# A change to a kernel

A Trainium2 kernel in Tile. Each change is traced through the code before it is run; then its result is given, and at the end why.

## The inputs

From the reference program:

~~~python
D_MODEL = 1024
BATCH = 1
SEQ = 1024
DEPTH = 2
DEC_BATCH = 8
DEC_SEQ = 4
PAST_LEN = 8192
PAGE_SIZE = 128
N_META = 16
N_EVEN = (DEPTH + 1) // 2
N_ODD = DEPTH // 2
D_SSM = D_MODEL // 2
SSM_GROUP = 16
N_SSM_GROUPS = D_SSM // SSM_GROUP
SSM_STATE = 64
D_SCONV = D_MODEL - D_SSM
SCONV_W = 3
D_IN_EVEN = D_SSM + 3 * D_SCONV
D_CONF = D_MODEL
CONF_W = 31
D_FF = ((8 * D_MODEL // 3 + 127) // 128) * 128
FFN_W = 3
EPS = 1e-6
kernel_name = 'hybrid_s5_shortconv_conformer_convffn_step'
_first_inputs = setup_inputs
_narrow_inputs = setup_inputs
~~~

The reference program's inputs, by name, type and shape:

~~~text
x_prompt: float32 [1, 1024, 1024]
x_sample: float32 [8, 4, 1024]
state_ssm_re: float32 [1, 8, 32, 64]
state_ssm_im: float32 [1, 8, 32, 64]
state_sconv: float32 [1, 8, 2, 512]
state_cconv: float32 [1, 8, 30, 1024]
state_ffn: float32 [2, 8, 2, 2816]
meta_tokens: float32 [16, 1024]
norm_mix: float32 [2, 1024]
norm_ffn: float32 [2, 1024]
norm_final: float32 [1024]
w_in_even: float32 [1, 1024, 2048]
ssm_lam_re: float32 [1, 32, 64]
ssm_lam_im: float32 [1, 32, 64]
ssm_log_dt: float32 [1, 32]
ssm_b_re: float32 [1, 32, 64, 16]
ssm_b_im: float32 [1, 32, 64, 16]
ssm_c_re: float32 [1, 32, 16, 64]
ssm_c_im: float32 [1, 32, 16, 64]
ssm_d: float32 [1, 512]
w_glu: float32 [1, 512, 512]
b_glu: float32 [1, 512]
w_sconv: float32 [1, 3, 512]
w_out_even: float32 [1, 1024, 1024]
w_conf_pw1: float32 [1, 1024, 2048]
b_conf_pw1: float32 [1, 2048]
w_conf_dw: float32 [1, 31, 1024]
conf_ln_g: float32 [1, 1024]
conf_ln_b: float32 [1, 1024]
w_conf_pw2: float32 [1, 1024, 1024]
b_conf_pw2: float32 [1, 1024]
w_ffn_up: float32 [2, 1024, 5632]
w_ffn_conv: float32 [2, 3, 2816]
w_ffn_down: float32 [2, 2816, 1024]
~~~

## The kernel

This version passes the check below.

~~~python
import math
from contextlib import ExitStack
import numpy as np
import concourse.bacc as bacc
import concourse.bass as bass
import concourse.tile as tile
from concourse import mybir
from concourse.bass_utils import run_bass_kernel_spmd
from concourse.masks import make_identity
F32 = mybir.dt.float32
F32R = mybir.dt.float32r
AF = mybir.ActivationFunctionType
ALU = mybir.AluOpType
PSUM = bass.MemoryType.PSUM
DRAM = bass.MemoryType.DRAM
P = 128
D = 1024
KT = D // P
NP_ = 1040
NS = 8
DS = 4
T = NP_ + NS * DS
HT = T // 2
HP1 = NP_ - HT
BLK = ((0, 272), (272, 264))
BOTH = (0, 1)
FF = 2816
FT = FF // P
Q = 8
NC = NP_ // Q
G = 32
GP = G // 2
ST = 64
SI = 16
UC = NC + 2 * NS
YC = NC + NS
APAD = 2 + NP_ + NS * 6
EPS = 1e-6
PI = math.pi
W31 = 30
MUL, ADD, SUB = ALU.mult, ALU.add, ALU.subtract
SPLIT0, SPLIT1 = 5, 5
NSLOT = 65
def build(nc, tc, ctx, a):
    sm = ctx.enter_context(tc.tile_pool(name="sm", bufs=1))
    sl = ctx.enter_context(tc.tile_pool(name="sl", bufs=1))
    wp = ctx.enter_context(tc.tile_pool(name="wp", bufs=3))
    ps = ctx.enter_context(tc.tile_pool(name="ps", bufs=8, space=PSUM))
    dr = ctx.enter_context(tc.tile_pool(name="dr", bufs=1, space=DRAM))
    V, A, PL, PE, SY = nc.vector, nc.scalar, nc.gpsimd, nc.tensor, nc.sync
    def slot(name, shape=None, dt=F32):
        shape = shape or [P, HT]
        assert math.prod(shape[1:]) <= 576
        t = sl.tile([P, 576], dt, tag="s", name=name, bufs=NSLOT)
        v = t[:shape[0], :math.prod(shape[1:])]
        if len(shape) > 2:
            n = " ".join(f"d{i}" for i in range(len(shape) - 1))
            v = v.rearrange(f"p ({n}) -> p {n}", **{f"d{i}": shape[i + 1] for i in range(len(shape) - 2)})
        return v
    def big(name, shape):
        n = math.prod(shape[1:])
        t = sl.tile([P, Q * UC], F32, tag="b", name=name, bufs=4)
        v = t[:shape[0], :n]
        if len(shape) > 2:
            n = " ".join(f"d{i}" for i in range(len(shape) - 1))
            v = v.rearrange(f"p ({n}) -> p {n}", **{f"d{i}": shape[i + 1] for i in range(len(shape) - 2)})
        return v
    def small(name, shape):
        return sm.tile(shape, F32, tag=name, name=name)
    def bank(name):
        return ps.tile([P, 512], F32, tag="ps", name=name)
    def load(name, shape):
        t = small(name, shape)
        SY.dma_start(t, a[name])
        return t
    def tt(o, x, y, op, e=V):
        e.tensor_tensor(o, x, y, op=op)
    def bc_(ap, n, shape):
        return ap.unsqueeze(n).to_broadcast(shape)
    state = dict(n=0, cyc=(V, PL))
    def weight(name, idx):
        raw = wp.tile([P, 1024], F32, tag="raw", name="raw", bufs=2)
        SY.dma_start(raw, a[name][idx])
        h = wp.tile([P, 1024], F32R, tag="wh", name="wh", bufs=3)
        l = wp.tile([P, 1024], F32R, tag="wl", name="wl", bufs=3)
        A.activation(h, raw, AF.Copy)
        e = state["cyc"][state["n"] % len(state["cyc"])]
        state["n"] += 1
        tt(l, raw, h.bitcast(F32), SUB, e)
        return h, l
    def dense(pairs, halves=BOTH):
        banks = {(hf, b): bank("mm") for hf in halves for b in range(2)}
        n = len(pairs)
        for k, (wh, wl, x) in enumerate(pairs):
            for i in range(3):
                for hf in halves:
                    xx = x[hf][1 if i == 1 else 0]
                    for b, (t0, n_) in enumerate(BLK):
                        PE.matmul(banks[hf, b][:, :n_], wl if i == 2 else wh, xx[:, t0:t0 + n_],
                                  start=(k == 0 and i == 0), stop=(k == n - 1 and i == 2))
        return banks
    def wslice(w, k):
        return w[0][:, k * P:(k + 1) * P], w[1][:, k * P:(k + 1) * P]
    def full_k(w, xs, halves=BOTH):
        return dense([wslice(w, k) + (xs[k],) for k in range(KT)], halves)
    def split(src, name, scale=None, eng=V):
        h = slot(name + "h", dt=F32R)
        l = slot(name + "l", dt=F32R)
        if scale is None:
            A.activation(h, src, AF.Copy)
            tt(l, src, h.bitcast(F32), SUB, eng)
        else:
            A.activation(h, src, AF.Copy, scale=scale)
            V.scalar_tensor_tensor(l, src, scale, h.bitcast(F32), op0=MUL, op1=SUB)
        return h, l
    def evac(dst, banks, hf, rs):
        for b, (t0, n) in enumerate(BLK):
            tt(dst[:, t0:t0 + n], banks[hf, b][:, :n], rs[hf][:, t0:t0 + n], MUL)
    ident = small("ident", [P, P])
    make_identity(nc, ident)
    ones = small("ones", [P, P])
    PL.memset(ones, 1.0 / D)
    eps = small("eps", [P, 1])
    PL.memset(eps, EPS)
    hpi = small("hpi", [P, 1])
    PL.memset(hpi, PI / 2)
    gam = load("gam", [P, 5, KT])
    class Norm:
        def __init__(self):
            self.acc = {}
        def add(self, x, hf, eng=PL):
            sq = slot("sq")
            A.activation(sq, x, AF.Square)
            if hf not in self.acc:
                self.acc[hf] = sq
            else:
                tt(self.acc[hf], self.acc[hf], sq, ADD, eng)
        def rstd(self, hf):
            r = slot("rstd")
            for t0, n in BLK:
                b = bank("nrm")
                PE.matmul(b[:, :n], ones, self.acc[hf][:, t0:t0 + n], start=True, stop=True)
                A.activation(r[:, t0:t0 + n], b[:, :n], AF.Sqrt, bias=eps)
                V.reciprocal(r[:, t0:t0 + n], r[:, t0:t0 + n])
            return r
    w0 = weight("w_in", 0)
    xraw = []
    xs = []
    for k in range(KT):
        x = [slot("x"), slot("x")]
        for hf in BOTH:
            SY.dma_start(x[hf], a["x"][:, k, hf * HT:(hf + 1) * HT])
        xs.append([split(x[hf], "xn", gam[:, 0, k:k + 1]) for hf in BOTH])
        xraw.append(x)
    nm = Norm()
    for k in range(KT):
        for hf in BOTH:
            nm.add(xraw[k][hf], hf)
    rstd = [nm.rstd(hf) for hf in BOTH]
    pk = slot("pk", [P, 36, GP])
    npk = [0]
    def carve(n):
        npk[0] += n
        return pk[:, npk[0] - n:npk[0]]
    lpk = carve(3)
    SY.dma_start(lpk, a["lpk"])
    lre, lim, ldt = [lpk[:, i] for i in range(3)]
    bcb, bcc = slot("bcb", [P, 2, GP, SI]), slot("bcc", [P, 2, GP, SI])
    SY.dma_start(bcb, a["bc"][:, 0:2])
    SY.dma_start(bcc, a["bc"][:, 2:4])
    dmat = load("dmat", [32, GP])
    dmask = load("dmask", [32, SI])
    h0 = load("h0", [P, 2, GP, NS])
    dt, are, aim, mag, rho, kk, aab = [carve(1)[:, 0] for _ in range(7)]
    A.activation(dt, ldt, AF.Exp)
    tt(are, lre, dt, MUL)
    tt(aim, lim, dt, MUL)
    A.activation(mag, are, AF.Exp)
    A.activation(rho, are, AF.Exp, scale=float(Q))
    MAGIC = 12582912.0
    V.tensor_scalar(kk, aim, 1.0 / (2 * PI), MAGIC, op0=MUL, op1=ADD)
    V.tensor_scalar(kk, kk, MAGIC, None, op0=SUB)
    c1 = 6.28125
    c2 = float(np.float32(np.round((2 * PI - c1) * 2 ** 20) / 2 ** 20))
    c3 = 2 * PI - c1 - c2
    for c in (c1, c2, c3):
        V.scalar_tensor_tensor(aim, kk, -c, aim, op0=MUL, op1=ADD)
    V.tensor_scalar(aim, aim, 3.1415925, -3.1415925, op0=ALU.min, op1=ALU.max)
    V.scalar_tensor_tensor(aab, aim, -1.0, aim, op0=MUL, op1=ALU.max)
    cs = carve(2)
    A.activation(cs[:, 1], aim, AF.Sin)
    A.activation(cs[:, 0], aab, AF.Sin, bias=hpi, scale=-1.0)
    t1, t2 = carve(4), carve(4)
    pk2 = slot("pk2", [P, 36, GP])
    pw = [pk2[:, 0:9], pk2[:, 9:18]]
    npw = pk2[:, 18:27]
    e2s = slot("e2", [P, 8, 2, GP])
    V.memset(pw[0][:, 0], 1.0)
    V.memset(pw[1][:, 0], 0.0)
    tt(pw[0][:, 1], mag, cs[:, 0], MUL)
    tt(pw[1][:, 1], mag, cs[:, 1], MUL)
    for n in (1, 2, 4):
        br, bi = [bc_(pw[c][:, n], 1, [P, n, GP]) for c in range(2)]
        ar, ai = pw[0][:, 1:1 + n], pw[1][:, 1:1 + n]
        tt(t1[:, :n], ar, br, MUL)
        tt(t2[:, :n], ai, bi, MUL)
        tt(pw[0][:, 1 + n:1 + 2 * n], t1[:, :n], t2[:, :n], SUB)
        tt(t1[:, :n], ar, bi, MUL)
        tt(t2[:, :n], ai, br, MUL)
        tt(pw[1][:, 1 + n:1 + 2 * n], t1[:, :n], t2[:, :n], ADD)
    V.tensor_scalar(npw, pw[1], -1.0, None, op0=MUL)
    def csquare(o, i):
        tt(t1[:, 0:2], i, i, MUL)
        tt(t1[:, 2], t1[:, 0], t1[:, 1], SUB)
        V.scalar_tensor_tensor(t1[:, 3], i[:, 0], 2.0, i[:, 1], op0=MUL, op1=MUL)
        tt(t2[:, 0:2], t1[:, 2:4], t1[:, 2:4], MUL)
        tt(t2[:, 2], t2[:, 0], t2[:, 1], ADD)
        V.tensor_scalar(t2[:, 3], t2[:, 2], -0.5, 1.5, op0=MUL, op1=ADD)
        tt(o, t1[:, 2:4], bc_(t2[:, 3], 1, [P, 2, GP]), MUL)
    cs2, cs4 = carve(2), carve(2)
    csquare(cs2, cs)
    csquare(cs4, cs2)
    csquare(e2s[:, 0], cs4)
    for i in range(1, 8):
        csquare(e2s[:, i], e2s[:, i - 1])
    nre = carve(1)[:, 0]
    V.tensor_scalar(nre, pw[0][:, 1], 1.0, None, op0=SUB)
    nim = pw[1][:, 1]
    tt(t1[:, 0], lre, lre, MUL)
    tt(t1[:, 1], lim, lim, MUL)
    tt(t1[:, 0], t1[:, 0], t1[:, 1], ADD)
    V.reciprocal(t1[:, 0], t1[:, 0])
    ff = carve(2)
    tt(t1[:, 1], nre, lre, MUL)
    tt(t1[:, 2], nim, lim, MUL)
    tt(t1[:, 1], t1[:, 1], t1[:, 2], ADD)
    tt(ff[:, 0], t1[:, 1], t1[:, 0], MUL)
    tt(t1[:, 1], nim, lre, MUL)
    tt(t1[:, 2], nre, lim, MUL)
    tt(t1[:, 1], t1[:, 1], t1[:, 2], SUB)
    tt(ff[:, 1], t1[:, 1], t1[:, 0], MUL)
    bb, bt = slot("bb", [P, 2, GP, SI]), slot("bt", [P, 2, GP, SI])
    fr, fi = [bc_(ff[:, c], 2, [P, GP, SI]) for c in range(2)]
    tt(bt[:, 0], bcb[:, 0], fr, MUL)
    tt(bt[:, 1], bcb[:, 1], fi, MUL)
    tt(bb[:, 0], bt[:, 0], bt[:, 1], SUB)
    tt(bt[:, 0], bcb[:, 1], fr, MUL)
    tt(bt[:, 1], bcb[:, 0], fi, MUL)
    tt(bb[:, 1], bt[:, 0], bt[:, 1], ADD)
    bd = [slot("bd", [P, GP, 2 * SI]) for _ in range(2)]
    for c in range(2):
        PL.memset(bd[c], 0.0)
        for g2 in range(2):
            hp = slice(g2 * ST, (g2 + 1) * ST)
            V.tensor_copy(bd[c][hp, :, g2 * SI:(g2 + 1) * SI], bb[hp, c])
    dm = small("dm", [32, GP, SI])
    tt(dm, bc_(dmat, 2, [32, GP, SI]), bc_(dmask, 1, [32, GP, SI]), MUL)
    pst = small("pst", [P, 2, GP])
    sst = small("sst", [P, 2, GP, NS])
    def s5_const(q):
        g0 = 4 * q
        gs = slice(g0, g0 + 4)
        x1, x2 = slot("x1", [P, 4, 9, SI]), slot("x2", [P, 4, 9, SI])
        vb = [slot("vb", [P, 4, Q, SI]) for _ in range(2)]
        pr, pi = [bc_(pw[c][:, 0:8, gs].rearrange("p n g -> p g n"), 3, [P, 4, Q, SI]) for c in range(2)]
        br, bi = [bc_(bb[:, c, gs], 2, [P, 4, Q, SI]) for c in range(2)]
        y1, y2 = x1[:, :, 0:8], x2[:, :, 0:8]
        tt(y1, pr, br, MUL)
        tt(y2, pi, bi, MUL)
        tt(vb[0], y1, y2, SUB)
        tt(y1, pr, bi, MUL)
        tt(y2, pi, br, MUL)
        tt(vb[1], y1, y2, ADD)
        ws = [slot("ws", [P, 4, P]) for _ in range(2)]
        for c in range(2):
            b = bank("tr")
            for g in range(4):
                PE.transpose(b[:, g * P:(g + 1) * P], vb[c][:, g].rearrange("p r i -> p (r i)"), ident)
            A.activation(ws[c].rearrange("p g m -> p (g m)"), b, AF.Copy)
        oc = [slot("oc", [P, 4, 9, SI]) for _ in range(2)]
        pr, pi, ni = [bc_(t[:, :, gs].rearrange("p n g -> p g n"), 3, [P, 4, 9, SI]) for t in (pw[0], pw[1], npw)]
        cr, ci = [bc_(bcc[:, c, gs], 2, [P, 4, 9, SI]) for c in range(2)]
        tt(x1, pr, cr, MUL)
        tt(x2, pi, ci, MUL)
        tt(oc[0], x1, x2, SUB)
        tt(x1, pr, ci, MUL)
        tt(x2, ni, cr, MUL)
        tt(oc[1], x2, x1, SUB)
        kp = big("kp", [32, 4, 240])
        PL.memset(kp[:, :, 0:112], 0.0)
        b = bank("kt")
        for g in range(4):
            for c in range(2):
                PE.matmul(b[0:32, g * P:(g + 1) * P], bd[c][:, g0 + g],
                          oc[c][:, g, 0:8].rearrange("p n o -> p (n o)"), start=(c == 0), stop=(c == 1))
        V.tensor_copy(kp[:, :, 112:240], b[0:32].rearrange("p (g n) -> p g n", g=4))
        tt(kp[:, :, 112:128], kp[:, :, 112:128], dm[:, gs], ADD)
        tm = big("tm", [P, 8, P])
        for r in range(Q):
            for g2 in range(2):
                SY.dma_start(tm[r * SI:(r + 1) * SI, g2:8:2], kp[g2 * SI:(g2 + 1) * SI, :, SI * r:SI * r + P])
        et = [slot("et", [P, 4, NC]) for _ in range(2)]
        V.memset(et[0][:, :, 0:1], 1.0)
        V.memset(et[1][:, :, 0:1], 0.0)
        n, i = 1, 0
        x1, x2 = [t.rearrange("p a b c -> p a (b c)") for t in (x1, x2)]
        while n < NC:
            m = min(n, NC - n)
            wr, wi = [bc_(e2s[:, i, c, gs], 2, [P, 4, m]) for c in range(2)]
            er, ei = et[0][:, :, 0:m], et[1][:, :, 0:m]
            y1, y2 = x1[:, :, 0:m], x2[:, :, 0:m]
            tt(y1, er, wr, MUL)
            tt(y2, ei, wi, MUL)
            tt(et[0][:, :, n:n + m], y1, y2, SUB)
            tt(y1, er, wi, MUL)
            tt(y2, ei, wr, MUL)
            tt(et[1][:, :, n:n + m], y1, y2, ADD)
            n, i = n + m, i + 1
        return ws, oc, tm, et
    du = [dr.tile([P, Q, UC], F32, tag=f"du{q}", name=f"du{q}") for q in range(4)]
    dy = [dr.tile([P, 8, YC], F32, tag=f"dy{q}", name=f"dy{q}") for q in range(4)]
    db = [dr.tile([P, T], F32, tag=f"db{q}", name=f"db{q}") for q in range(4)]
    def cj(t, hf, b):
        t0, n = BLK[b]
        n = min(n, (HT if hf == 0 else HP1) - t0)
        return t[:, t0:t0 + n].rearrange("p (c j) -> p c j", j=Q), (hf * HT + t0) // Q, n // Q
    def sj(t, o=HP1):
        return t[:, o:o + NS * DS].rearrange("p (s j) -> p s j", j=DS)
    SB = HP1 - BLK[1][0]
    def u_tile(q, w):
        banks = full_k(w, xs)
        up = big("up", [P, Q, UC])
        PL.memset(up[:, 0:4, 0:NS], 0.0)
        PL.memset(up[:, 4:8, NS + NC:], 0.0)
        for hf in BOTH:
            for b in range(2):
                r, c0, n = cj(rstd[hf], hf, b)
                tt(up[:, :, NS + c0:NS + c0 + n].rearrange("p j c -> p c j"),
                   banks[hf, b][:, :n * Q].rearrange("p (c j) -> p c j", j=Q), r, MUL)
        s, rs = sj(banks[1, 1], SB), sj(rstd[1])
        tt(up[:, 4:8, 0:NS].rearrange("p j c -> p c j"), s, rs, MUL)
        tt(up[:, 0:4, NS + NC:].rearrange("p j c -> p c j"), s, rs, MUL)
        SY.dma_start(du[q], up)
        u = big("u", [P, 8, UC])
        for r in range(Q):
            SY.dma_start(u[r * SI:(r + 1) * SI], du[q][:, Q - 1 - r].rearrange("(g i) c -> i g c", i=SI))
        return u
    def s5_main(q, u, cst):
        ws, oc, tm, et = cst
        gs = slice(4 * q, 4 * q + 4)
        s = [slot("ss", [P, 4, YC]) for _ in range(2)]
        for c in range(2):
            for gg in range(2):
                b = bank("s")
                bv = b[:, :2 * YC].rearrange("p (g n) -> p g n", g=2)
                for g in range(2):
                    for g2 in range(2):
                        gp = 2 * gg + g
                        PE.matmul(bv[g2 * ST:(g2 + 1) * ST, g], ws[c][:, gp, g2 * ST:(g2 + 1) * ST],
                                  u[:, 2 * gp + g2, 0:YC], start=True, stop=True)
                A.activation(s[c][:, 2 * gg:2 * gg + 2], bv, AF.Copy)
        sp = [t[:, :, NS:] for t in s]
        x1 = [slot("xa", [P, 4, NC]) for _ in range(2)]
        x2 = [slot("xb", [P, 4, NC]) for _ in range(2)]
        er, ei = et
        tt(x1[0], er, sp[0], MUL)
        tt(x1[1], er, sp[1], MUL)
        tt(x2[0], ei, sp[1], MUL)
        tt(x2[1], ei, sp[0], MUL)
        tt(x1[0], x1[0], x2[0], ADD)
        tt(x1[1], x1[1], x2[1], SUB)
        hp = [slot("hp", [P, 4, YC]) for _ in range(2)]
        for c in range(2):
            for g in range(4):
                V.tensor_tensor_scan(x2[c][:, g], rho[:, 4 * q + g:4 * q + g + 1].to_broadcast([P, NC]),
                                     x1[c][:, g], 0.0, op0=MUL, op1=ADD)
        tt(x1[0], er, x2[0], MUL)
        tt(x1[1], ei, x2[1], MUL)
        tt(hp[0][:, :, 1:1 + NC], x1[0], x1[1], SUB)
        tt(x1[0], er, x2[1], MUL)
        tt(x1[1], ei, x2[0], MUL)
        tt(hp[1][:, :, 1:1 + NC], x1[0], x1[1], ADD)
        for c in range(2):
            PL.memset(hp[c][:, :, 0:1], 0.0)
            PL.tensor_copy(pst[:, c, gs].unsqueeze(2), hp[c][:, :, NC:NC + 1])
            PL.tensor_copy(hp[c][:, :, NC:], h0[:, c, gs])
        p4r, p4i = [bc_(pw[c][:, 4, gs], 2, [P, 4, NS]) for c in range(2)]
        hr, hi = h0[:, 0, gs], h0[:, 1, gs]
        y1, y2 = x1[0][:, :, 0:NS], x1[1][:, :, 0:NS]
        tt(y1, p4r, hr, MUL)
        tt(y2, p4i, hi, MUL)
        tt(y1, y1, y2, SUB)
        tt(sst[:, 0, gs], y1, s[0][:, :, 0:NS], ADD)
        tt(y1, p4r, hi, MUL)
        tt(y2, p4i, hr, MUL)
        tt(y1, y1, y2, ADD)
        tt(sst[:, 1, gs], y1, s[1][:, :, 0:NS], ADD)
        for gg in range(2):
            y = slot("y", [P, 4, YC])
            for g2 in range(2):
                hs = slice(g2 * ST, (g2 + 1) * ST)
                b = bank("y")
                bv = b[:, :2 * YC].rearrange("p (g n) -> p g n", g=2)
                for i in range(2):
                    gp = 2 * gg + i
                    PE.matmul(bv[:, i], tm[:, 2 * gp + g2], u[:, 2 * gp + g2, NS:], start=True, stop=False)
                    for c in range(2):
                        PE.matmul(bv[:, i], oc[c][hs, gp, 1:9].rearrange("p n o -> p (n o)"), hp[c][hs, gp],
                                  start=False, stop=(c == 1))
                A.activation(y[:, g2:4:2], bv, AF.Gelu_apprx_tanh)
            SY.dma_start(dy[q][:, 4 * gg:4 * gg + 4], y)
    def conv3(dst, src, w, n):
        A.activation(dst[:, :n], src[:, 0:n], AF.Copy, scale=w[:, 0:1])
        for k in (1, 2):
            V.scalar_tensor_tensor(dst[:, :n], src[:, k:k + n], w[:, k:k + 1], dst[:, :n], op0=MUL, op1=ADD)
    def s6(t, n):
        return t[:, n:n + 6 * NS].rearrange("p (s j) -> p s j", j=6)
    def last2(t, n):
        return t[:, n - 6:n + 6 * NS].rearrange("p (s j) -> p s j", j=6)[:, :, 4:6]
    scin = load("sconv_in", [P, 4, NS, 2])
    scw = load("w_sconv", [P, 4, 3])
    scout = small("scout", [P, 4, NS + 1, 2])
    def z_tile(i):
        banks = full_k(weight("w_in", 4 + i), xs)
        xb = [slot("xb") for _ in BOTH]
        for hf in BOTH:
            evac(xb[hf], banks, hf, rstd)
        banks = full_k(weight("w_in", 12 + i), xs)
        gc = [slot("gc") for _ in BOTH]
        for hf in BOTH:
            evac(gc[hf], banks, hf, rstd)
        tp = big("tp", [P, APAD])
        PL.memset(tp[:, 0:2], 0.0)
        PL.tensor_copy(s6(tp, 2 + NP_)[:, :, 0:2], scin[:, i])
        tt(tp[:, 2:2 + HT], xb[0], gc[0], MUL)
        tt(tp[:, 2 + HT:2 + NP_], xb[1][:, :HP1], gc[1][:, :HP1], MUL)
        tt(s6(tp, 2 + NP_)[:, :, 2:6], sj(xb[1]), sj(gc[1]), MUL)
        PL.tensor_copy(scout[:, i], last2(tp, 2 + NP_))
        c = big("c", [P, APAD])
        conv3(c, tp, scw[:, i], APAD - 2)
        banks = full_k(weight("w_in", 8 + i), xs)
        gb = [slot("gb") for _ in BOTH]
        for hf in BOTH:
            evac(gb[hf], banks, hf, rstd)
        tt(gb[0], gb[0], c[:, :HT], MUL)
        tt(gb[1][:, :HP1], gb[1][:, :HP1], c[:, HT:NP_], MUL)
        tt(sj(gb[1]), sj(gb[1]), s6(c, 2 + NP_)[:, :, 0:4], MUL)
        for hf in BOTH:
            SY.dma_start(db[i][:, hf * HT:(hf + 1) * HT], gb[hf])
    us, csts = [u_tile(0, w0)], [s5_const(0)]
    for i in range(4):
        if i < 3:
            us.append(u_tile(i + 1, weight("w_in", i + 1)))
        s5_main(i, us[i], csts[i])
        if i < 3:
            csts.append(s5_const(i + 1))
        z_tile(i)
    SY.dma_start(a["o_pst"], pst)
    SY.dma_start(a["o_sst"], sst)
    SY.dma_start(a["o_sconv"], scout)
    ybs = []
    for i in range(4):
        r = []
        for hf in BOTH:
            yb = slot("yb")
            SY.dma_start(yb, db[i][:, hf * HT:(hf + 1) * HT])
            r.append(split(yb, "ybs"))
        ybs.append(r)
    bglu = load("b_glu", [P, 4])
    def views(yt, t, hf):
        c0, n = (0, HT // Q) if hf == 0 else (HT // Q, HP1 // Q)
        r = []
        for jh in range(2):
            o = t[:, :n * Q].rearrange("p (c j) -> p c j", j=Q)[:, :, 4 * jh:4 * jh + 4]
            r.append((yt[jh][:, :, c0:c0 + n].rearrange("p j c -> p c j"), o))
        if hf == 1:
            r.append((yt[0][:, :, NC:].rearrange("p j s -> p s j"), sj(t)))
        return r
    yat, yal = [], []
    for q in range(4):
        yt = []
        for jh in range(2):
            ya = slot("ya", [P, 4, YC])
            for j in range(4):
                jj = 4 * jh + j
                SY.dma_start(ya[:, j], dy[q][jj * SI:(jj + 1) * SI].rearrange("o g c -> g o c"))
            yt.append(ya)
        r = []
        for hf in BOTH:
            h, l = slot("yah", dt=F32R), slot("yal", dt=F32R)
            for src, o in views(yt, h, hf):
                A.activation(o, src, AF.Copy)
            for (src, o), (_, hh) in zip(views(yt, l, hf), views(yt, h, hf)):
                tt(o, src, hh.bitcast(F32), SUB)
            r.append((h, l))
        yat.append(yt)
        yal.append(r)
    yfs = []
    for m2 in range(2):
        w = weight("w_glu", m2)
        for m in range(2):
            mi = 2 * m2 + m
            banks = dense([wslice(w, m * 4 + k) + (yal[k],) for k in range(4)])
            r = []
            for hf in BOTH:
                sg = slot("sg")
                for b, (t0, n) in enumerate(BLK):
                    A.activation(sg[:, t0:t0 + n], banks[hf, b][:, :n], AF.Sigmoid, bias=bglu[:, mi:mi + 1])
                for src, o in views(yat[mi], sg, hf):
                    tt(o, src, o, MUL)
                r.append(split(sg, "yf"))
            yfs.append(r)
    def residual(get_pairs, done, xres, halves=BOTH, bias=None):
        for m in range(KT):
            banks = dense(get_pairs(m), halves)
            for hf in halves:
                x = xres[m][hf]
                for b, (t0, n) in enumerate(BLK):
                    if bias is None:
                        tt(x[:, t0:t0 + n], banks[hf, b][:, :n], x[:, t0:t0 + n], ADD)
                    else:
                        V.scalar_tensor_tensor(x[:, t0:t0 + n], banks[hf, b][:, :n], bias[:, m:m + 1],
                                               x[:, t0:t0 + n], op0=ADD, op1=ADD)
                if done:
                    done(m, x, hf)
    def next_norm(gi):
        nm = Norm()
        xs = [[None, None] for _ in range(KT)]
        def done(m, x, hf):
            xs[m][hf] = split(x, "xn", gam[:, gi, m:m + 1])
            nm.add(x, hf)
        return nm, xs, done
    xres = []
    for m in range(KT):
        r = []
        for hf in BOTH:
            x = slot("xr")
            SY.dma_start(x, a["x"][:, m, hf * HT:(hf + 1) * HT])
            r.append(x)
        xres.append(r)
    nm, xs0, done = next_norm(2)
    kmap = ybs + yfs
    def pairs_out(m):
        w = weight("w_out", m)
        return [wslice(w, k) + (kmap[k],) for k in range(KT)]
    residual(pairs_out, done, xres)
    rs0 = [nm.rstd(hf) for hf in BOTH]
    class FFN:
        def __init__(self, layer, xs, rs):
            self.layer, self.xs, self.rs = layer, xs, rs
            self.fw = sm.tile([P, FT, 3], F32, tag="fw", name="fw")
            SY.dma_start(self.fw, a["w_fconv"][layer])
            self.fin = sm.tile([P, FT, NS, 2], F32, tag="fin", name="fin")
            SY.dma_start(self.fin, a["ffn_in"][layer])
            self.fout = sm.tile([P, FT, NS + 1, 2], F32, tag="fout", name="fout")
            self.carry = sm.tile([P, FT, 2], F32, tag="carry", name="carry")
        def up(self, f, halves):
            rs, fw = self.rs, self.fw[:, f]
            banks = full_k(weight("w_up", (self.layer * FT + f) * 2), self.xs, halves)
            ap = big("ap", [P, APAD])
            first = halves[0] == 0
            if first:
                PL.memset(ap[:, 0:2], 0.0)
            else:
                PL.tensor_copy(ap[:, 0:2], self.carry[:, f])
            o = 2
            for hf in halves:
                for b, (t0, n) in enumerate(BLK):
                    n = min(n, (HT if hf == 0 else HP1) - t0)
                    tt(ap[:, o:o + n], banks[hf, b][:, :n], rs[hf][:, t0:t0 + n], MUL)
                    o += n
            n = o - 2
            if 1 in halves:
                PL.tensor_copy(s6(ap, o)[:, :, 0:2], self.fin[:, f])
                tt(s6(ap, o)[:, :, 2:6], sj(banks[1, 1], SB), sj(rs[1]), MUL)
                PL.tensor_copy(self.fout[:, f], last2(ap, o))
                n = o - 2 + 6 * NS
            else:
                PL.tensor_copy(self.carry[:, f], ap[:, HT:HT + 2])
            c = big("c", [P, APAD])
            conv3(c, ap, fw, n)
            s = {}
            p = 0
            for hf in halves:
                s[hf] = slot("s")
                m = HT if hf == 0 else HP1
                A.activation(s[hf][:, :m], c[:, p:p + m], AF.Silu)
                p += m
                if hf == 1:
                    A.activation(sj(s[1]), s6(c, p + 2)[:, :, 0:4], AF.Silu)
                tt(s[hf], s[hf], rs[hf], MUL, PL)
            banks = full_k(weight("w_up", (self.layer * FT + f) * 2 + 1), self.xs, halves)
            r = {}
            for hf in halves:
                for b, (t0, n) in enumerate(BLK):
                    tt(s[hf][:, t0:t0 + n], banks[hf, b][:, :n], s[hf][:, t0:t0 + n], MUL)
                r[hf] = split(s[hf], "h")
            return r
        def down(self, g, hs, halves, done):
            ws = [weight("w_down", self.layer * FT + 2 * g + i) for i in range(2)]
            residual(lambda m: [wslice(ws[i], m) + (hs[i],) for i in range(2)], done, xres, halves)
        def run(self, groups, halves, done=None):
            hs = [self.up(2 * groups[0], halves), self.up(2 * groups[0] + 1, halves)]
            for i, g in enumerate(groups):
                more = i + 1 < len(groups)
                nxt = [self.up(2 * groups[i + 1], halves)] if more else []
                self.down(g, hs, halves, None if more else done)
                if more:
                    nxt.append(self.up(2 * groups[i + 1] + 1, halves))
                hs = nxt
        def finish(self):
            SY.dma_start(a["o_ffn"][self.layer], self.fout)
    NG = FT // 2
    f0 = FFN(0, xs0, rs0)
    nm1, xs1, done1 = next_norm(1)
    rs1 = [None, None]
    if NG - SPLIT0:
        f0.run(list(range(NG - SPLIT0)), BOTH)
    gl = list(range(NG - SPLIT0, NG))
    f0.run(gl, (0,), done1)
    rs1[0] = nm1.rstd(0)
    bp1 = load("b_pw1", [P, 2, KT])
    cw = load("w_dw", [P, KT, 31])
    lng, lnb = load("ln_g", [P, KT]), load("ln_b", [P, KT])
    bp2 = load("b_pw2", [P, KT])
    vps = [[None, None] for _ in range(KT)]
    vss = [None] * KT
    def pw1(hf):
        for i in range(KT):
            banks = full_k(weight("w_pw1", KT + i), xs1, (hf,))
            sg = slot("sg")
            evac(sg, banks, hf, rs1)
            A.activation(sg, sg, AF.Sigmoid, bias=bp1[:, 1, i:i + 1])
            banks = full_k(weight("w_pw1", i), xs1, (hf,))
            aa = slot("aa")
            evac(aa, banks, hf, rs1)
            n = HT if hf == 0 else HP1
            vp = slot("vp", [P, W31 + n])
            vps[i][hf] = vp
            if hf == 0:
                PL.memset(vp[:, 0:W31], 0.0)
            else:
                PL.tensor_copy(vp[:, 0:W31], vps[i][0][:, HT:HT + W31])
            b = bp1[:, 0, i:i + 1]
            V.scalar_tensor_tensor(vp[:, W31:], aa[:, :n], b, sg[:, :n], op0=ADD, op1=MUL)
            if hf == 1:
                vs = slot("vs", [P, NS, W31 + DS])
                vss[i] = vs
                SY.dma_start(vs[:, :, 0:W31], a["cconv_in"][:, i])
                V.scalar_tensor_tensor(vs[:, :, W31:], sj(aa), b, sj(sg), op0=ADD, op1=MUL)
                SY.dma_start(a["o_cp"][:, i], vp[:, HP1:])
                SY.dma_start(a["o_cs"][:, i], vs[:, :, DS:])
    def conv31(hf):
        cts = []
        n = HT if hf == 0 else HP1
        for i in range(KT):
            c = slot("cv")
            vp = vps[i][hf]
            V.tensor_scalar(c[:, :n], vp[:, 0:n], cw[:, i, 0:1], None, op0=MUL)
            for k in range(1, 31):
                V.scalar_tensor_tensor(c[:, :n], vp[:, k:k + n], cw[:, i, k:k + 1], c[:, :n], op0=MUL, op1=ADD)
            if hf == 1:
                for s0 in (0, 4):
                    win = slot("win", [P, 4, DS, 31])
                    for j in range(DS):
                        tt(win[:, :, j], vss[i][:, s0:s0 + 4, j:j + 31], bc_(cw[:, i], 1, [P, 4, 31]), MUL, PL)
                    V.tensor_reduce(sj(c)[:, s0:s0 + 4], win, axis=mybir.AxisListType.X, op=ADD)
            cts.append(c)
        def mean(ts):
            acc = slot("lacc")
            tt(acc, ts[0], ts[1], ADD, PL)
            for t in ts[2:]:
                tt(acc, acc, t, ADD, PL)
            r = []
            for t0, n in BLK:
                b = bank("mu")
                PE.matmul(b[:, :n], ones, acc[:, t0:t0 + n], start=True, stop=True)
                r.append(b)
            return r
        mu = mean(cts)
        mus = slot("mus")
        for b, (t0, n) in enumerate(BLK):
            A.activation(mus[:, t0:t0 + n], mu[b][:, :n], AF.Copy)
        acc = None
        for i in range(KT):
            tt(cts[i], cts[i], mus, SUB)
            sq = slot("sq")
            A.activation(sq, cts[i], AF.Square)
            if acc is None:
                acc = sq
            else:
                tt(acc, acc, sq, ADD, PL)
        lr = slot("lr")
        for t0, n in BLK:
            b = bank("va")
            PE.matmul(b[:, :n], ones, acc[:, t0:t0 + n], start=True, stop=True)
            A.activation(lr[:, t0:t0 + n], b[:, :n], AF.Sqrt, bias=eps)
            V.reciprocal(lr[:, t0:t0 + n], lr[:, t0:t0 + n])
        r = []
        for i in range(KT):
            tt(cts[i], cts[i], lr, MUL, PL)
            A.activation(cts[i], cts[i], AF.Silu, scale=lng[:, i:i + 1], bias=lnb[:, i:i + 1])
            r.append(split(cts[i], "cs"))
        return r
    def pw2(hf, cs_, done):
        def pairs_pw2(m):
            w = weight("w_pw2", m)
            return [wslice(w, k) + ({hf: cs_[k]},) for k in range(KT)]
        residual(pairs_pw2, done, xres, (hf,), bp2)
    pw1(0)
    f0.run(gl, (1,), done1)
    rs1[1] = nm1.rstd(1)
    f0.finish()
    csA = conv31(0)
    pw1(1)
    nm2, xs2, done2 = next_norm(3)
    pw2(0, csA, done2)
    rs2 = [nm2.rstd(0), None]
    f1 = FFN(1, xs2, rs2)
    gl = list(range(SPLIT1))
    f1.run(gl, (0,))
    csB = conv31(1)
    pw2(1, csB, done2)
    rs2[1] = nm2.rstd(1)
    f1.run(gl, (1,))
    nm4 = Norm()
    f1.run(list(range(SPLIT1, NG)), BOTH, lambda m, x, hf: nm4.add(x, hf))
    f1.finish()
    for hf in BOTH:
        r = nm4.rstd(hf)
        for m in range(KT):
            x = xres[m][hf]
            V.scalar_tensor_tensor(x, x, gam[:, 4, m:m + 1], r, op0=MUL, op1=MUL)
            SY.dma_start(a["o_y"][:, m, hf * HT:(hf + 1) * HT], x)
def tiles(w):
    w = np.asarray(w)
    k, m = w.shape
    return np.ascontiguousarray(w.reshape(k // P, P, m // P, P).transpose(2, 1, 0, 3)).reshape(m // P, P, -1)
def pairs(v):
    v = np.asarray(v)
    v = v.reshape((G // 2, 2 * ST) + v.shape[2:])
    return np.ascontiguousarray(np.moveaxis(v, 1, 0))
_OUTS = {
    "o_y": (P, KT, T), "o_pst": (P, 2, G // 2), "o_sst": (P, 2, G // 2, NS), "o_sconv": (P, 4, NS + 1, 2),
    "o_cp": (P, KT, 30), "o_cs": (P, KT, NS, 30), "o_ffn": (2, P, FT, NS + 1, 2),
}
def layout(i):
    i = {k: np.asarray(v) for k, v in i.items()}
    d = {}
    x = np.concatenate([i["meta_tokens"], i["x_prompt"][0], i["x_sample"].reshape(-1, D)], 0)
    d["x"] = np.ascontiguousarray(x.T.reshape(KT, P, T).transpose(1, 0, 2))
    g = np.stack([i["norm_mix"][0], i["norm_mix"][1], i["norm_ffn"][0], i["norm_ffn"][1], i["norm_final"]])
    d["gam"] = np.ascontiguousarray(g.reshape(5, KT, P).transpose(2, 0, 1))
    d["lpk"] = np.ascontiguousarray(np.stack([
        pairs(i["ssm_lam_re"][0]), pairs(i["ssm_lam_im"][0]),
        pairs(np.repeat(i["ssm_log_dt"][0][:, None], ST, 1))], 1))
    d["bc"] = np.ascontiguousarray(np.stack([
        pairs(i["ssm_b_re"][0]), pairs(i["ssm_b_im"][0]),
        pairs(i["ssm_c_re"][0].transpose(0, 2, 1)), pairs(i["ssm_c_im"][0].transpose(0, 2, 1))], 1))
    d["dmat"] = np.ascontiguousarray(i["ssm_d"][0].reshape(G // 2, 32).T)
    d["dmask"] = np.tile(np.eye(SI, dtype=np.float32), (2, 1))
    d["h0"] = np.ascontiguousarray(np.stack([
        pairs(i["state_ssm_re"][0].transpose(1, 2, 0)), pairs(i["state_ssm_im"][0].transpose(1, 2, 0))], 1))
    d["w_in"] = tiles(i["w_in_even"][0])
    d["sconv_in"] = np.ascontiguousarray(i["state_sconv"][0].reshape(NS, 2, 4, P).transpose(3, 2, 0, 1))
    d["w_sconv"] = np.ascontiguousarray(i["w_sconv"][0].reshape(3, 4, P).transpose(2, 1, 0))
    d["w_glu"] = np.ascontiguousarray(tiles(i["w_glu"][0]).reshape(2, 2, P, 512).transpose(0, 2, 1, 3)).reshape(2, P, 1024)
    d["b_glu"] = np.ascontiguousarray(i["b_glu"][0].reshape(4, P).T)
    wo = i["w_out_even"][0]
    d["w_out"] = tiles(np.concatenate([wo[512:], wo[:512]], 0))
    wu = i["w_ffn_up"].reshape(2, KT, P, 2, FT, P).transpose(0, 4, 3, 2, 1, 5)
    d["w_up"] = np.ascontiguousarray(wu).reshape(2 * FT * 2, P, 1024)
    d["w_down"] = np.ascontiguousarray(i["w_ffn_down"].reshape(2 * FT, P, 1024))
    d["w_fconv"] = np.ascontiguousarray(i["w_ffn_conv"].reshape(2, 3, FT, P).transpose(0, 3, 2, 1))
    d["ffn_in"] = np.ascontiguousarray(i["state_ffn"].reshape(2, NS, 2, FT, P).transpose(0, 4, 3, 1, 2))
    d["w_pw1"] = tiles(i["w_conf_pw1"][0])
    d["b_pw1"] = np.ascontiguousarray(i["b_conf_pw1"][0].reshape(2, KT, P).transpose(2, 0, 1))
    d["w_dw"] = np.ascontiguousarray(i["w_conf_dw"][0].reshape(31, KT, P).transpose(2, 1, 0))
    for n, s in (("ln_g", "conf_ln_g"), ("ln_b", "conf_ln_b"), ("b_pw2", "b_conf_pw2")):
        d[n] = np.ascontiguousarray(i[s][0].reshape(KT, P).T)
    d["w_pw2"] = tiles(i["w_conf_pw2"][0])
    d["cconv_in"] = np.ascontiguousarray(i["state_cconv"][0].reshape(NS, 30, KT, P).transpose(3, 2, 0, 1))
    return d
def kernel(**inputs):
    d = layout(inputs)
    nc = bacc.Bacc("TRN2", target_bir_lowering=False, num_devices=1)
    a = {k: nc.dram_tensor(k, v.shape, mybir.dt.from_np(v.dtype), kind="ExternalInput").ap() for k, v in d.items()}
    for k, s in _OUTS.items():
        a[k] = nc.dram_tensor(k, s, F32, kind="ExternalOutput").ap()
    with tile.TileContext(nc) as tc, ExitStack() as ctx:
        build(nc, tc, ctx, a)
    r = run_bass_kernel_spmd(nc, [d], core_ids=[0]).results[0]
    y = r["o_y"].transpose(1, 0, 2).reshape(D, T).T
    y_p = np.ascontiguousarray(y[16:NP_])[None]
    y_s = np.ascontiguousarray(y[NP_:]).reshape(NS, DS, D)
    ps_ = r["o_pst"].transpose(1, 2, 0).reshape(2, 1, 1, G, ST)
    ss_ = r["o_sst"].transpose(1, 3, 2, 0).reshape(2, 1, NS, G, ST)
    sc = r["o_sconv"].transpose(2, 3, 1, 0).reshape(NS + 1, 2, 512)
    cp = r["o_cp"].transpose(2, 1, 0).reshape(1, 1, 30, D)
    cs = r["o_cs"].transpose(2, 3, 1, 0).reshape(1, NS, 30, D)
    fo = r["o_ffn"].transpose(0, 3, 4, 2, 1).reshape(2, NS + 1, 2, FF)
    c = np.ascontiguousarray
    return (y_p, y_s, c(ps_[0]), c(ps_[1]), c(sc[None, 0:1]), c(cp), c(fo[:, 0:1]),
            c(ss_[0]), c(ss_[1]), c(sc[None, 1:]), c(cs), c(fo[:, 1:]))
~~~

## The check

Each version is built for the chip and then run in the instruction-level simulator with its race detector on. The run must end, and the outputs must be finite and agree with the reference within bounds. A version can fail by a data race, a semaphore race, a deadlock, NaN or inf, wrong values, a read of memory that it has not written, or a refusal by the build. The simulator fills memory that was never written with NaN and refuses most reads of bytes that still belong to an earlier tile. Tile gives a tile its slot at its first write; tiles of one tag take their slots in the order in which the code first writes them, while other ready work may be reordered; a deadlock over slots is found when the kernel is built. The race detector takes semaphore waits and drains, with what follows from them, as order. Queue order serves between TensorE's matmuls and transposes, except in the row-tile case below; on another engine it does not order a compute instruction's write after an earlier compute instruction's read, whatever the distance. It also counts as data races, when nothing orders them, two engines on one PSUM bank and 32-partition quadrant, reads included; two matmuls from different row tiles of one tiling mode into one bank and quadrant; and two Pool instructions in which different Q7 cores both read or both write the same 16 partitions, the cores being counted from each operand's start partition. A wait on an engine's compute instruction covers its earlier compute instructions. Most reads of SBUF or PSUM bytes last written under another tensor's name are refused, padding included.

## Change 1, to the kernel above

~~~diff
--- before.py
+++ after.py
@@ -39,8 +39,9 @@
 PI = math.pi
 W31 = 30
 MUL, ADD, SUB = ALU.mult, ALU.add, ALU.subtract
-SPLIT0, SPLIT1 = 5, 5
-NSLOT = 65
+SPLIT0, SPLIT1 = 16, 16
+NSLOT = 61
+WB = 4
 def build(nc, tc, ctx, a):
     sm = ctx.enter_context(tc.tile_pool(name="sm", bufs=1))
     sl = ctx.enter_context(tc.tile_pool(name="sl", bufs=1))
@@ -81,8 +82,8 @@
     def weight(name, idx):
         raw = wp.tile([P, 1024], F32, tag="raw", name="raw", bufs=2)
         SY.dma_start(raw, a[name][idx])
-        h = wp.tile([P, 1024], F32R, tag="wh", name="wh", bufs=3)
-        l = wp.tile([P, 1024], F32R, tag="wl", name="wl", bufs=3)
+        h = wp.tile([P, 1024], F32R, tag="wh", name="wh", bufs=WB)
+        l = wp.tile([P, 1024], F32R, tag="wl", name="wl", bufs=WB)
         A.activation(h, raw, AF.Copy)
         e = state["cyc"][state["n"] % len(state["cyc"])]
         state["n"] += 1
@@ -125,6 +126,18 @@
     hpi = small("hpi", [P, 1])
     PL.memset(hpi, PI / 2)
     gam = load("gam", [P, 5, KT])
+    def tick():
+        for f in state.get("fill", ()):
+            f[2] += f[1]
+            while f[2] >= 1:
+                f[2] -= 1
+                next(f[0], None)
+    def fill(*gens):
+        state["fill"] = [[g, r, 0.0] for g, r in gens]
+    def drain():
+        for f in state.pop("fill", ()):
+            for _ in f[0]:
+                pass
     class Norm:
         def __init__(self):
             self.acc = {}
@@ -144,18 +157,18 @@
                 V.reciprocal(r[:, t0:t0 + n], r[:, t0:t0 + n])
             return r
     w0 = weight("w_in", 0)
+    xs = []
+    nm = Norm()
     xraw = []
-    xs = []
     for k in range(KT):
-        x = [slot("x"), slot("x")]
-        for hf in BOTH:
-            SY.dma_start(x[hf], a["x"][:, k, hf * HT:(hf + 1) * HT])
-        xs.append([split(x[hf], "xn", gam[:, 0, k:k + 1]) for hf in BOTH])
-        xraw.append(x)
-    nm = Norm()
+        xh = [slot("x") for _ in BOTH]
+        for hf in BOTH:
+            A.dma_start(xh[hf], a["x"][:, k, hf * HT:(hf + 1) * HT])
+        xs.append([split(xh[hf], "xn", gam[:, 0, k:k + 1]) for hf in BOTH])
+        xraw.append(xh)
     for k in range(KT):
         for hf in BOTH:
-            nm.add(xraw[k][hf], hf)
+            nm.add(xraw[k][hf], hf, (V, PL)[hf])
     rstd = [nm.rstd(hf) for hf in BOTH]
     pk = slot("pk", [P, 36, GP])
     npk = [0]
@@ -523,6 +536,7 @@
                                                x[:, t0:t0 + n], op0=ADD, op1=ADD)
                 if done:
                     done(m, x, hf)
+            tick()
     def next_norm(gi):
         nm = Norm()
         xs = [[None, None] for _ in range(KT)]
@@ -579,6 +593,7 @@
                 PL.tensor_copy(self.carry[:, f], ap[:, HT:HT + 2])
             c = big("c", [P, APAD])
             conv3(c, ap, fw, n)
+            tick()
             s = {}
             p = 0
             for hf in halves:
@@ -595,28 +610,29 @@
                 for b, (t0, n) in enumerate(BLK):
                     tt(s[hf][:, t0:t0 + n], banks[hf, b][:, :n], s[hf][:, t0:t0 + n], MUL)
                 r[hf] = split(s[hf], "h")
+            tick()
             return r
-        def down(self, g, hs, halves, done):
-            ws = [weight("w_down", self.layer * FT + 2 * g + i) for i in range(2)]
-            residual(lambda m: [wslice(ws[i], m) + (hs[i],) for i in range(2)], done, xres, halves)
+        def down(self, fs, hs, halves, done):
+            ws = [weight("w_down", self.layer * FT + f) for f in fs]
+            residual(lambda m: [wslice(w, m) + (h,) for w, h in zip(ws, hs)], done, xres, halves)
         def run(self, groups, halves, done=None):
-            hs = [self.up(2 * groups[0], halves), self.up(2 * groups[0] + 1, halves)]
-            for i, g in enumerate(groups):
+            hs = [self.up(f, halves) for f in groups[0]]
+            for i, fs in enumerate(groups):
                 more = i + 1 < len(groups)
-                nxt = [self.up(2 * groups[i + 1], halves)] if more else []
-                self.down(g, hs, halves, None if more else done)
+                nxt = [self.up(groups[i + 1][0], halves)] if more else []
+                self.down(fs, hs, halves, None if more else done)
                 if more:
-                    nxt.append(self.up(2 * groups[i + 1] + 1, halves))
+                    nxt += [self.up(f, halves) for f in groups[i + 1][1:]]
                 hs = nxt
         def finish(self):
             SY.dma_start(a["o_ffn"][self.layer], self.fout)
-    NG = FT // 2
+    def grp(lo, hi, n):
+        return [list(range(f, f + n)) for f in range(lo, hi, n)]
     f0 = FFN(0, xs0, rs0)
     nm1, xs1, done1 = next_norm(1)
     rs1 = [None, None]
-    if NG - SPLIT0:
-        f0.run(list(range(NG - SPLIT0)), BOTH)
-    gl = list(range(NG - SPLIT0, NG))
+    f0.run(grp(0, FT - SPLIT0, 2), BOTH)
+    gl = grp(FT - SPLIT0, FT, 4)
     f0.run(gl, (0,), done1)
     rs1[0] = nm1.rstd(0)
     bp1 = load("b_pw1", [P, 2, KT])
@@ -650,22 +666,39 @@
                 V.scalar_tensor_tensor(vs[:, :, W31:], sj(aa), b, sj(sg), op0=ADD, op1=MUL)
                 SY.dma_start(a["o_cp"][:, i], vp[:, HP1:])
                 SY.dma_start(a["o_cs"][:, i], vs[:, :, DS:])
-    def conv31(hf):
-        cts = []
+    def conv_tile(i, hf, cts, on_pool):
+        c = slot("cv")
+        cts[i] = c
         n = HT if hf == 0 else HP1
-        for i in range(KT):
-            c = slot("cv")
-            vp = vps[i][hf]
-            V.tensor_scalar(c[:, :n], vp[:, 0:n], cw[:, i, 0:1], None, op0=MUL)
-            for k in range(1, 31):
-                V.scalar_tensor_tensor(c[:, :n], vp[:, k:k + n], cw[:, i, k:k + 1], c[:, :n], op0=MUL, op1=ADD)
-            if hf == 1:
-                for s0 in (0, 4):
-                    win = slot("win", [P, 4, DS, 31])
-                    for j in range(DS):
-                        tt(win[:, :, j], vss[i][:, s0:s0 + 4, j:j + 31], bc_(cw[:, i], 1, [P, 4, 31]), MUL, PL)
-                    V.tensor_reduce(sj(c)[:, s0:s0 + 4], win, axis=mybir.AxisListType.X, op=ADD)
-            cts.append(c)
+        vp = vps[i][hf]
+        for k in range(31):
+            w = cw[:, i, k:k + 1]
+            if on_pool:
+                t = c if k == 0 else slot("cp")
+                A.activation(t[:, :n], vp[:, k:k + n], AF.Copy, scale=w)
+                if k:
+                    tt(c[:, :n], c[:, :n], t[:, :n], ADD, PL)
+            elif k == 0:
+                V.tensor_scalar(c[:, :n], vp[:, 0:n], w, None, op0=MUL)
+            else:
+                V.scalar_tensor_tensor(c[:, :n], vp[:, k:k + n], w, c[:, :n], op0=MUL, op1=ADD)
+            yield
+        if hf == 1:
+            for s0 in (0, 4):
+                win = slot("win", [P, 4, DS, 31])
+                for j in range(DS):
+                    tt(win[:, :, j], vss[i][:, s0:s0 + 4, j:j + 31], bc_(cw[:, i], 1, [P, 4, 31]), MUL,
+                       V if on_pool else PL)
+                V.tensor_reduce(sj(c)[:, s0:s0 + 4], win, axis=mybir.AxisListType.X, op=ADD)
+            yield
+    def conv31(hf, out):
+        cts = [None] * KT
+        own = ((0, 1, 3, 4, 6), (2, 5, 7))
+        def chain(on_pool):
+            for i in own[on_pool]:
+                yield from conv_tile(i, hf, cts, on_pool)
+        return cts, chain(0), chain(1)
+    def lnorm(cts, out):
         def mean(ts):
             acc = slot("lacc")
             tt(acc, ts[0], ts[1], ADD, PL)
@@ -690,41 +723,52 @@
                 acc = sq
             else:
                 tt(acc, acc, sq, ADD, PL)
+            yield
         lr = slot("lr")
         for t0, n in BLK:
             b = bank("va")
             PE.matmul(b[:, :n], ones, acc[:, t0:t0 + n], start=True, stop=True)
             A.activation(lr[:, t0:t0 + n], b[:, :n], AF.Sqrt, bias=eps)
             V.reciprocal(lr[:, t0:t0 + n], lr[:, t0:t0 + n])
-        r = []
         for i in range(KT):
             tt(cts[i], cts[i], lr, MUL, PL)
             A.activation(cts[i], cts[i], AF.Silu, scale=lng[:, i:i + 1], bias=lnb[:, i:i + 1])
-            r.append(split(cts[i], "cs"))
-        return r
+            out.append(split(cts[i], "cs"))
+            yield
     def pw2(hf, cs_, done):
         def pairs_pw2(m):
             w = weight("w_pw2", m)
             return [wslice(w, k) + ({hf: cs_[k]},) for k in range(KT)]
         residual(pairs_pw2, done, xres, (hf,), bp2)
     pw1(0)
+    csA, csB = [], []
+    def convs(hf, out, ticks):
+        cts, gv, gp = conv31(hf, out)
+        def both():
+            yield from gv
+            for _ in gp:
+                pass
+            yield from lnorm(cts, out)
+        fill((both(), 180 / ticks), (gp, 100 / ticks))
+    convs(0, csA, SPLIT0 * 8)
     f0.run(gl, (1,), done1)
     rs1[1] = nm1.rstd(1)
     f0.finish()
-    csA = conv31(0)
+    drain()
     pw1(1)
     nm2, xs2, done2 = next_norm(3)
     pw2(0, csA, done2)
     rs2 = [nm2.rstd(0), None]
     f1 = FFN(1, xs2, rs2)
-    gl = list(range(SPLIT1))
+    gl = grp(0, SPLIT1, 4)
+    convs(1, csB, SPLIT1 * 8)
     f1.run(gl, (0,))
-    csB = conv31(1)
+    drain()
     pw2(1, csB, done2)
     rs2[1] = nm2.rstd(1)
     f1.run(gl, (1,))
     nm4 = Norm()
-    f1.run(list(range(SPLIT1, NG)), BOTH, lambda m, x, hf: nm4.add(x, hf))
+    f1.run(grp(SPLIT1, FT, 2), BOTH, lambda m, x, hf: nm4.add(x, hf))
     f1.finish()
     for hf in BOTH:
         r = nm4.rstd(hf)
~~~

### Trace

1. The diff in order.
- Constants: `SPLIT0, SPLIT1` go from 5 groups to 16 tiles of `FT`; `NSLOT` 65 to 61; `WB = 4`.
- `weight`: tags "wh" and "wl" go from 3 to 4 bufs.
- New `tick`, `fill`, `drain` over generators held in `state["fill"]`.
- Prologue: x loads move to `A.dma_start`; the norm adds alternate V and PL.
- `tick()` in `residual` and twice in `up`.
- `down`/`run` take lists of f; `grp` builds groups of 2 (both halves) or 4 (one half).
- `conv31` becomes two chains (V; ACT plus Pool with slots "cp"), and `lnorm` is a generator.
- Both convolutions are interleaved with `f0.run(gl, (1,))` and `f1.run(gl, (0,))`; `drain()` ends each.

2. Space. A slot is 576*4 = 2304 bytes per partition; four fewer save 9216. The weights add 2*4096 = 8192. The net change is -1024 bytes, so space closes.

3. Groups. `grp(0, 6, 2)` gives [0,1],[2,3],[4,5]; `grp(6, 22, 4)` gives four lists, the last [18..21]. Layer 1: `grp(0,16,4)`, then `grp(16,22,2)` with 16..21. All 22 tiles are covered once per half. `carry[:, f]` is written in half 0 before half 1 reads it. In `down` four weights are taken, hence `WB = 4`. They are all live through the eight m, and nothing in `residual` allocates a weight. The previous `up` weights are released by matmuls that do not need the new ones. Closed.

4. Generators. `f0.run(gl,(1,))` makes 16*2 + 4*8 = 64 ticks; the rates are 180/128 and 100/128, so about 90 V steps and 50 Pool steps happen there. The V chain has 5*31 = 155 steps and the Pool chain 93. `drain()` runs `both()` first: rest of `gv`, rest of `gp`, then `lnorm`. So every `cts[i]` is set before `mean`. No `tick` is called inside a generator, so there is no re-entry. `csA` has eight pairs before `pw2(0, csA, done2)`. Closed.

5. Engine legality. The Pool add works on SBUF slots `c` and `t` only. The ACT copy with `scale=w` takes a [P,1] operand. The window product on V writes all of `win`. The columns of `c` above n = 504 for half 1 are written by the reduce: 504 + 32 = 536. Closed.

6. Slots, both-half phase. Held: `xres` 16, `xs0` 32, `rs0` 2 = 50; `hs` 8 gives 58; the next `up` holds `s` twice, 60; `h` 61; `l` would be 62. Does this block for ever? The matmuls of `down` read only `hs`, the weights and banks, and `residual` takes no slot when `done` is None. They run while `l` waits, then `hs` gives back 8. It is a stall, not a cycle.

7. Slots, half 0 with `done1`. After the last `up`, `xs0` half 0 (16) and `rs0[0]` are released: 33 + 8 + 16 + acc + sq = 59. `pw1(0)`: 50 held, seven `vp` plus sg, aa, vp = 60. Both fit in 61.

8. Slots, half 1 of layer 0 with the convolution. Base `xres` 16, `xs0` half 1 16, `rs0[1]` 1, `vp` 8 = 41. Adding `hs` 8, `s` and split 3, and two or three `cv` with a "cp" stays under 61. In `drain()`: `xres` 16, `vp` 8, `xs1` half 1 16, `rs1[1]` 1 = 41; the end of `lnorm` holds 16 `cs`, one `cv` and `lr` = 59. It fits.

9. Slots, `pw1(1)`. At entry: `xres` 16, `vps[.][0]` 8, `xs1[.][1]` 16, `rs1[1]` 1, `csA` h and l 16 = 57. Each i takes `sg`, `aa`, then `vp`, whose first write is
`PL.tensor_copy(vp[:, 0:W31], vps[i][0][:, HT:HT + W31])`.
That copy releases the old `vp`; then `vs` is taken and stays until the half-1 convolution; `sg` and `aa` are released after `scalar_tensor_tensor(vs[:, :, W31:], sj(aa), b, sj(sg), ...)`. The net growth is one per i.
- i=0: 58, 59, 60; old vp gone 59; vs 60; end 58.
- i=1: 59, 60, 61; 60; vs 61; end 59.
- i=2: `sg` 60, `aa` 61, `vp` would be 62, above `NSLOT = 61`.

10. Does the same count contradict the passing 65? There i=5 peaks at 57+5+3 = 65, and i=6 needs 66, so it also waits. What frees it is work beyond it: `pw2(0)` matmuls read `csA`. Before them in the order of tag "ps" lie only the banks of i=7: two for each `full_k(..., (hf,))`, four in all, whose `evac` waits for `sg` and `aa` slots behind `vp`. Four of the 8 banks stay free. `pw2` then runs all eight m: its banks are emptied by the add into `xres`, which takes no slot, although the split in `done2` waits. After m=7 the 16 `csA` slots return and `vp` proceeds. So the old count agrees with a pass.

11. The same test with 61. Blocked at `vp` of i=2, the banks of i=2 are already evacuated. Then i=3 fills 2 banks for the gate and 2 for the value, and i=4 fills 4: all 8. None can be evacuated, because `evac(sg, ...)` first writes a slot that comes after `vp` of i=2 in tag "s". The gate banks of i=5 get no bank, and the `pw2` banks come after those of i=5, 6, 7 in tag "ps". So no `pw2` matmul can be placed, and `csA` keeps 16 slots.

12. Could another holder give way? `xs1[.][1]` and `rs1[1]` are read by i=3..7. `vps[j][0]` for j=2..7 is released only by its own copy into a new `vp`. The `vp` and `vs` tiles of i=0, 1 are read by the half-1 convolution, filled after `pw2`. The slots of `xres` half 0 and half 1 are read to the end of the kernel. `sg` and `aa` of i=2 wait for `vp` itself. `WB = 4` adds weight room but no bank. Nothing is left to release, so the cycle is closed.

13. Remaining places, briefly. The prologue loads on the ACT queue write the same slots under the same names, and Tile orders the splits after them. `nm.add` on V with half 0 uses its own accumulator. No fault seen there.

14. Weighing. The cycle in steps 9 to 12 depends only on tag order and counts, not on timing, and the same count explains why 65 was enough. It is expected when the kernel is built, before any value is computed. The forecast is a slot deadlock in `pw1(1)` at i=2.

Verdict before the run: it deadlocks (chance of passing: 6 in 100).

### Result

The version deadlocked.

~~~text
DeadlockException: Deadlock detected!
Tile vp_15163 (needed by I-15164, InstTensorCopy from kernel.py::659) is waiting for a slot of tag 's' of pool 'sl' (bufs=61); all of that tag's slots are held by aa_15160, csh_14744, csh_14750, csh_14756, csh_14762, csh_14768, csh_14774, csh_14780, csh_14786, csl_14745, csl_14751, csl_14757, csl_14763, csl_14769, csl_14775, csl_14781, csl_14787, rstd_14482, sg_15100, vp_10453, vp_10575, vp_10697, vp_10819, vp_10941, vp_11063, vp_14909, vp_15036, vs_14912, vs_15039, xnh_14198, xnh_14237, xnh_14276, xnh_14315, xnh_14352, xnh_14391, xnh_14431, xnh_14470, xnl_14199, xnl_14238, xnl_14277, xnl_1431 [cut]
Tile mm_15431 (needed by I-15433, InstMatmult from kernel.py::100) is waiting for a slot of tag 'ps' of pool 'ps' (bufs=8); all of that tag's slots are held by mm_15177, mm_15178, mm_15237, mm_15238, mm_15304, mm_15305, mm_15364, mm_15365.
Tile wh_15681 (needed by I-15683, InstActivation from kernel.py::87) is waiting for a slot of tag 'wh' (without tag= or offset=, a tile's tag is its name) of pool 'wp' (bufs=4); all of that tag's slots are held by wh_15427, wh_15487, wh_15554, wh_15614.
Tile raw_15806 (needed by I-15807, InstDMACopy from kernel.py::84) is waiting for a slot of tag 'raw' (without tag= or offset=, a tile's tag is its name) of pool 'wp' (bufs=2); all of that tag's slots are held by raw_15679, raw_15739.
If the tiles on a line above must be live at the same time, raise bufs= for their tag or give some of them another tag.
  line 834, in kernel: with tile.TileContext(nc) as tc, ExitStack() as ctx:
~~~

## Trying a fix

Steps 9 to 12 found it: `vp_15163` is i=2 of `pw1(1)`, with 16 `csh`/`csl` held at bufs=61 and all eight `mm` banks taken. A repair must hold fewer slots there; running `lnorm` after `pw1(1)` keeps eight `cv` instead, without new space.

~~~diff
--- before.py
+++ after.py
@@ -749,7 +749,7 @@
             for _ in gp:
                 pass
-            yield from lnorm(cts, out)
         fill((both(), 180 / ticks), (gp, 100 / ticks))
-    convs(0, csA, SPLIT0 * 8)
+        return lnorm(cts, out)
+    lnA = convs(0, csA, SPLIT0 * 8)
     f0.run(gl, (1,), done1)
     rs1[1] = nm1.rstd(1)
@@ -757,4 +757,6 @@
     drain()
     pw1(1)
+    for _ in lnA:
+        pass
     nm2, xs2, done2 = next_norm(3)
     pw2(0, csA, done2)
@@ -762,7 +764,9 @@
     f1 = FFN(1, xs2, rs2)
     gl = grp(0, SPLIT1, 4)
-    convs(1, csB, SPLIT1 * 8)
+    lnB = convs(1, csB, SPLIT1 * 8)
     f1.run(gl, (0,))
     drain()
+    for _ in lnB:
+        pass
     pw2(1, csB, done2)
     rs2[1] = nm2.rstd(1)
~~~

`pw1(1)` now enters with 16 + 8 + 16 + 1 + 8 = 49 slots and peaks at 59 in i=7. The later `lnorm` peaks near 50. The risk is in layer 1, not reached before: its half-0 run with the convolution wants about 63, and `pw2` also exceeds 61. Both should only stall, since the matmuls that free `hs` or the `cs` pairs take no slot, and banks of tag "ps" stay free for them. Space is unchanged. Chance of passing: 86 in 100.

The patched version passed the check.

The run confirms that the build gets past `pw1(1)` and layer 1 with `NSLOT = 61` and `WB = 4`, and that the outputs agree; the patched version was not run on a chip. It does not confirm the counts of 59 and 50. The patch cures the fault. It gives up `lnorm` ahead of `pw1(1)` and inside the ticks, which the about 90 V steps never reached. "must hold fewer slots" is too strong: `NSLOT = 65` together with `WB = 3` gives back the slots that were enough before. `WB = 3` does not go with groups of four as `down` is written, since `down` keeps four weights live through the eight m; with this `down` it would also need groups of two. Neither was run. The estimate of about 63 for the half-0 run of layer 1 is too low, because up to five `cv` can be live there: 49 + 8 + 3 + 5 and one "cp" allow up to 66. That too is only a stall, as the pass shows. The `lnB` hunk keeps its code order and was not tested alone.

## Why change 1 failed

The deciding rule, in the check's text: a slot is taken at first write, in code order within a tag. Tags "s" and "ps" both follow it, so a tile that waits for a slot also holds back the banks whose `evac` writes come behind it.

Before the change, 65 slots put the first wait at i=6. Only the four banks of i=7 lay ahead of `pw2`, which could run and free `csA`.

On a chip. The build stops while the instructions are being ordered, so no program exists and nothing reaches a chip.

The trace in hindsight. Steps 9 to 12 decided it and hold. Step 8 is false in "two or three `cv`": finished `cv` tiles stay in `cts`, and 90 V steps plus 50 Pool steps at 31 per tile start three and two, so five. Its bound survives: 41 + 8 + 3 + 5 and one "cp" is 58. Step 10's account of 65 slots agrees with the passing kernel. The first result said nothing of the values from the interleaved convolutions, since the build stopped first; the patched version, which keeps them interleaved, passed.

To carry over. When a change lowers a shared tag's bufs or keeps more of its tiles live, count the live tiles at each phase where old and new sets overlap. At the first tile that must wait, check whether the work that frees slots can still get its PSUM banks, given the banks taken by earlier work whose evacuation is behind that tile.
